# A change to a kernel

A Trainium2 kernel in raw Bass. Each change is traced through the code before it is run; then its result is given, and at the end why.

## The inputs

From the reference program:

~~~python
D_MODEL = 1024
BATCH = 1
SEQ = 128
DEPTH = 4
DEC_BATCH = 1
DEC_SEQ = 256
PAST_LEN = 128
GRID_W = 64
N_MIXERS = 3
N_GDN = (DEPTH + 2) // 3
N_GQA = (DEPTH + 1) // 3
N_MLA = DEPTH // 3
GDN_HEADS = 8
GDN_DK = 128
GDN_DV = 128
GDN_CONV = 5
GDN_CHUNK = 64
GDN_QKV = GDN_HEADS * (2 * GDN_DK + GDN_DV)
GDN_IN = GDN_QKV + GDN_HEADS * GDN_DV + 4 * GDN_HEADS
DT_MIN = 0.001
DT_MAX = 0.1
GQA_HEADS = 8
GQA_KV_HEADS = 2
GQA_GROUP = GQA_HEADS // GQA_KV_HEADS
GQA_HEAD_DIM = 128
GQA_IN = (GQA_HEADS + 2 * GQA_KV_HEADS) * GQA_HEAD_DIM
MLA_HEADS = 8
MLA_Q_LORA = 512
MLA_KV_LORA = 256
MLA_NOPE = 128
MLA_ROPE = 64
MLA_V = 128
MLA_IN = MLA_Q_LORA + MLA_KV_LORA + MLA_ROPE
N_EXPERTS = 16
N_GROUPS = 4
EXPERTS_PER_GROUP = N_EXPERTS // N_GROUPS
GROUP_SCORE_TOPK = 2
TOP_K = 2
D_EXPERT = 256
ROPE_THETA = 10000.0
Q_BLOCK = 128
ALPHA = (2 * DEPTH) ** 0.25
BETA_INIT = (8 * DEPTH) ** -0.25
NORM_EPS = 1e-6
kernel_name = "hybrid_flow_trunk_ctx_prefix_step"
~~~

The reference program's inputs, by name, type and shape:

~~~text
x_prompt: float32 [1, 128, 1024]
x_sample: float32 [1, 256, 1024]
state_gdn: float32 [1, 2, 2, 8, 128, 128]
cache_gqa_k: float32 [1, 1, 128, 2, 128]
cache_gqa_v: float32 [1, 1, 128, 2, 128]
cache_mla_ckv: float32 [1, 1, 128, 256]
cache_mla_krope: float32 [1, 1, 128, 64]
c: float32 [1, 1024]
c_ctx: float32 [1024]
w_ada: float32 [4, 1024, 6144]
b_ada: float32 [4, 6144]
ln_mix_g: float32 [4, 1024]
ln_mix_b: float32 [4, 1024]
ln_ffn_g: float32 [4, 1024]
ln_ffn_b: float32 [4, 1024]
gdn_w_in: float32 [2, 1024, 4128]
gdn_conv: float32 [2, 5, 3072]
gdn_a_log: float32 [2, 2, 8]
gdn_dt_bias: float32 [2, 2, 8]
gdn_norm_g: float32 [2, 128]
gdn_w_out: float32 [2, 1024, 1024]
gqa_w_in: float32 [1, 1024, 1536]
gqa_q_norm: float32 [1, 128]
gqa_k_norm: float32 [1, 128]
gqa_w_out: float32 [1, 1024, 1024]
mla_w_in: float32 [1, 1024, 832]
mla_q_norm: float32 [1, 512]
mla_kv_norm: float32 [1, 256]
mla_w_q_up: float32 [1, 512, 1536]
mla_w_kv_up: float32 [1, 256, 2048]
mla_w_out: float32 [1, 1024, 1024]
router_w: float32 [1024, 16]
router_b: float32 [16]
moe_w_gate: float32 [4, 16, 1024, 256]
moe_w_up: float32 [4, 16, 1024, 256]
moe_w_down: float32 [4, 16, 256, 1024]
~~~

## The kernel

This version passes the check below. Parts that the changes do not touch are left out, as marked.

~~~python
from collections import namedtuple
from contextlib import ExitStack
import numpy as np
import concourse.bass as bass
from concourse import mybir
F32 = mybir.dt.float32
F32R = mybir.dt.float32r
I32 = mybir.dt.int32
ALU = mybir.AluOpType
ACT = mybir.ActivationFunctionType
AX = mybir.AxisListType
P = 128
D = 1024
KT = D // P
CTX, LAT = 128, 256
T = CTX + LAT
# ... lines 17 to 19 left out
DEPTH = 4
# ... lines 21 to 26 left out
NE, NG, EPG = 16, 4, 4
# ... lines 28 to 38 left out
BLOCKS = 2 * NG
# ... lines 40 to 55 left out
for _p in range(3):
# ... lines 57 to 60 left out
SWEEP_TURNS = {5: 2, 11: 3, 17: 4, 19: 5, 21: 6, 23: 7}
CTXS, LATS = slice(0, CTX), slice(CTX, T)
QK_SCALE = P ** -0.5
MLA_SCALE = (P + P // 2) ** -0.5
OUT_UNITS = [UNIT] * 4
MIX_UNITS = {
    "gdn": [UNIT] * (2 * H) + OUT_UNITS,
# ... lines 68 to 74 stand in the diff
    if _x == 8:
        MOE_STEPS.append(("W", 1, 0))
    MOE_STEPS.append(("U", _x // EPG, _x % EPG))
    if _x == 0:
        MOE_STEPS.append(("W", 0, 0))
    if _x in (4, 5):
        MOE_STEPS += [("G", 1, 4 * (_x - 4) + m) for m in range(2)]
    if _late:
        MOE_STEPS.append(("S", _group, 2 * _turn))
    if _x >= 2:
        MOE_STEPS.append(("D", (_x - 2) // EPG, (_x - 2) % EPG))
    if _x in (4, 5):
        MOE_STEPS += [("G", 1, 4 * (_x - 4) + m) for m in range(2, 4)]
    if _late:
        MOE_STEPS.append(("S", _group, 2 * _turn + 1))
    if _x >= 1:
        MOE_STEPS.append(("T", (_x - 1) // EPG, (_x - 1) % EPG))
MOE_STEPS += [("D", 3, 2), ("T", 3, 3), ("D", 3, 3)] + [("S", 3, q) for q in range(4)]
MOE_UNITS = [(j, e, part) for kind, j, e in MOE_STEPS if kind in "UD" for part in ((0, 1) if kind == "U" else (2,))]
# ... lines 94 to 100 stand in the diff
        for _k in range(4 if _kind == "U" else 2):
# ... lines 102 to 107 stand in the diff
    if _kind == "W":
        _open.insert(0, ("w", _j, _e, None))
    elif _kind != "D":
        _open.append((_kind.lower(), _j, _e, None))
    elif _e == EPG - 1:
        _open.append(("y", _j, _e, None))
MOE_FOLLOW += _open
MOE_PIECES = _p
# ... lines 116 to 131 left out
        for half in range(2):
# ... lines 133 to 146 left out
    for l, kind in enumerate(KINDS):
# ... lines 148 to 176 left out
def const_table():
    c = np.zeros((P, CONST_COLS), np.float32)
    def put(name, a):
# ... lines 180 to 198 left out
    for n in (P, P // 2):
# ... lines 200 to 211 left out
        put(f"cos{n}", np.tile(np.cos(ang), (copies, 1)))
        put(f"sin{n}", np.tile(np.sin(ang), (copies, 1)))
# ... lines 214 to 231 left out
SCAN_STEPS = [(0, 0), (1, 0), (0, 1), (1, 1), (0, 2), (0, 3)]
def both_tile(t, half):
    return 3 - t if half and t else t
def scan_plan():
    plan = {}
    for r, (seg, k) in enumerate(SCAN_STEPS):
        base, size = ((CTX, LAT), (0, CTX))[seg]
        chunks = size // CHUNK
        before = SCAN_STEPS.index((seg, k - 1)) if k else None
# ... lines 241 to 266 left out
    def step(self, ins):
        ins.then_inc(self.sem, 1)
        self.n += 1
    def wait(self):
        self.eng.wait_ge(self.sem, self.base + self.n)
# ... lines 272 to 278 left out
def trunk(nc, I, O):
    unit_at, n_units = unit_plan()
    with ExitStack() as ctx:
# ... lines 282 to 299 left out
        flags = sb("flags", [P, NG, 3], I32)
        SCRATCH = 20700
        with nc.sbuf_tensor("bufo", [P, KT, T], F32) as bufo, nc.sbuf_tensor("scratch", [P, SCRATCH], F32) as scratch:
            pass
        ps = ctx.enter_context(nc.psum_tensor("ps", [P, 8, 512], F32))
# ... lines 305 to 388 left out
        e_yhi, e_ylo = sb("e_yhi", [P, D], F32R), sb("e_ylo", [P, D], F32R)
        e_put = sb("e_put", [P, 2, T], F32R)
        e_hidT = sb("e_hidT", [P, 2, 2, 2, P], F32R)
        e_hi, e_lo = sb("e_hi", [P, TT, D], F32R), sb("e_lo", [P, TT, D], F32R)
        e_pick = sb("e_pick", [P, TT, 2 * P], F32R)
        spare = bufh[:, :, :].rearrange("p k t -> p (k t)")
        e_sg, e_hid = (spare[:, o:o + 2 * DE].rearrange("p (b c) -> p b c", b=2) for o in (PIECE, PIECE + 2 * DE))
# ... lines 396 to 401 stand in the diff
        e_rs = sb("e_rs", [P, 2, TT * NE])
        rows = lnt[:, 1, :].rearrange("p (n e) -> p n e", n=8)
        e_rt = [rows[:, n, :] for n in range(8)] + [e_rs[:, n, :] for n in range(2)]
        e_sid = sb("e_sid", [P, 3, TT])
        e_cnt = sb("e_cnt", [P, NG])
        params_in, rest_in, consts_in, x_in = sems("params_in rest_in consts_in x_in")
        ring_full = [sem(f"ring_full{i}") for i in range(RING)]
        ring_free = sem("ring_free")
        cond_ready, h_act, h_dve, ax_ready, mod_ready = sems("cond_ready h_act h_dve ax_ready mod_ready")
# ... lines 411 to 434 left out
        (cs_mm, rt_part, rt_taken, rt_mm, score_ready, oh_ready, rk_mm, sid_ready, row2_mm, row2_ready, tk_mm, tk_hi, tk_lo,
         flags_ready, comb_ready) = sems(
# ... lines 437 to 440 left out
        F = moe_sems("f_")
        X = moe_sems("x_")
        x_w = sem("x_w")
        tiles_at, n_tiles = {}, 0
        for l, kind in enumerate(KINDS):
# ... lines 446 to 451 left out
        def unit(u):
            return ring[:, u % RING, :]
        def landed(eng, u, turn=0):
            eng.wait_ge(ring_full[u % RING], turn * 16 + 16 * (u // RING + 1))
# ... lines 456 to 501 left out
        def _(sp):
            first_params = PARAMS["ln_g"][0]
            sp.dma_start(par[:, 0:first_params], I["params"][:, 0:first_params]).then_inc(params_in, 16)
            def load(src, u, cols=UNIT):
                if u >= RING:
                    used(sp, u - RING)
                sp.dma_start(unit(u)[:, 0:cols], src).then_inc(ring_full[u % RING], 16)
# ... lines 509 to 517 left out
            for l, kind in enumerate(KINDS):
                u0, uo = unit_at["mix", l], unit_at["out", l]
# ... lines 520 to 556 left out
                u0 = unit_at["moe", l]
# ... lines 558 to 567 left out
        def _(pe):
# ... lines 569 to 584 left out
            def project(l, stage, first, n, rhs, banks, wait_bank, tiles=None):
                u0 = unit_at["mix" if stage == "in" else "out", l]
# ... lines 587 to 738 left out
            def gram(l, n):
# ... lines 740 to 745 left out
                for t in range(TT):
                    for half in range(2):
                        cols = slice(P * t + 64 * half, P * t + 64 * half + 64)
# ... lines 749 to 1188 left out
            def gather_piece(l, pair, m):
                at = 16 * l + 8 * pair + m
                half, q = divmod(m, 4)
                if m == 0:
                    pe.wait_ge(F["pick"], 2 * l + pair + 1)
                    pe.wait_ge(tk_hi, 2 * TT * (l + 1))
                if m == 4:
                    pe.wait_ge(tk_lo, 2 * TT * (l + 1))
                if m >= 2:
                    pe.wait_ge(F["ga_ev"], at - 1)
                out = ps[:, 5 + q % 2, :].rearrange("p (g f c) -> p g f c", g=2, f=2)
                for f in range(2):
                    ft = 2 * q + f
                    for t in range(TT):
                        last = mm(out[:, :, f, :], (e_hi, e_lo)[half][:, t, P * ft:P * ft + P], e_pick[:, t, :],
                                  start=(t == 0), stop=(t == TT - 1))
                last.then_inc(F["ga"], 1)
            def pair_weights(l, pair, comb):
                pe.wait_ge(comb_ready, l + 1)
                pe.wait_ge(row2_ready, l + 1)
# ... lines 1209 to 1214 left out
            def gather_block(n, comb_cols):
                pe.wait_ge(X["pick"], n + 1)
                for half, part in enumerate((e_hi, e_lo)):
                    for q in range(2):
                        if half:
                            pe.wait_ge(X["ga_ev"], n * 4 + q + 1)
                        for ft in range(4 * q, 4 * q + 4):
                            for t in range(TT):
                                last = mm(ps[:, 5 + q, P * (ft % 4):P * (ft % 4) + P],
                                          part[:, t, P * ft:P * ft + P], x_pick[:, t, :],
                                          start=(t == 0), stop=(t == TT - 1))
                        last.then_inc(X["ga"], 1)
                for t in range(TT):
                    last = mm(ps[:, 7, 96:100], x_pick[:, t, :].bitcast(F32), comb_cols(t),
                              start=(t == 0), stop=(t == TT - 1))
                last.then_inc(X["ga"], 1)
            def transpose_hidden(S, n, b):
                pe.wait_ge(S["hid"], n + 1)
                for m in range(2):
                    last = nc.tensor.transpose(ps[:, 2, 256 * b + P * m:256 * b + P * m + P],
                                               e_hid[:, b, P * m:P * m + P], ident)
                last.then_inc(S["tr"], 1)
# ... lines 1237 to 1242 left out
            def down(S, n, p, e, k):
                b = p % SPLITS
                pe.wait_ge(S["whi"], n + 1)
                pe.wait_ge(S["wlo"], n + 1)
                for y in range(2):
                    cols = slice(512 * y, 512 * y + 512)
                    last = split_products(ps[:, 3 + y, :], [e_hidT[:, e % 2, part, k, :] for part in range(2)],
                                          e_whi[:, b, cols], e_wlo[:, b, cols],
                                          e == 0 and k == 0, e == EPG - 1 and k == 1, S is F and p % 2 == 1 and y == 0)
                last.then_inc(S["wfree"], 1)
            def scatter_piece(S, n, q, put, banks, first_of_two):
                for ft in (2 * q, 2 * q + 1):
                    if ft % 4 == 0:
                        pe.wait_ge(S["yhi"], 2 * n + ft // 4 + 1)
                        pe.wait_ge(S["ylo"], 2 * n + ft // 4 + 1)
                    if ft >= len(banks):
                        pe.wait_ge(S["sc_ev"], n * KT + (ft - len(banks) + 1))
# ... lines 1260 to 1267 stand in the diff
                pe.wait_ge(S["whi"], n + 1)
                pe.wait_ge(S["wlo"], n + 1)
                for m in range(2):
                    kt, cols = 2 * k + m, slice(512 * m, 512 * m + 512)
                    last = split_products(ps[:, e % 2, :], [e_hs[:, j, part, kt, :] for part in range(2)],
# ... lines 1273 to 1278 stand in the diff
                    wait_h(pe, 2 * l + 1, kt)
                    g = kt % 4
                    last = mm(ps[32 * g:32 * g + 32, 4, 0:T], router_w[:, kt, :], bufh[:, kt, :],
                              start=(kt < 4), stop=(kt >= 4))
                last.then_inc(rt_part, 1)
                def token_tile(n):
                    half, t = n // TT, n % TT
# ... lines 1286 to 1299 left out
                token_tile(2)
                oh = e_rt[8][:, 0:TT * NG].rearrange("p (t g) -> p t g", t=TT)
                pe.wait_ge(oh_ready, l + 1)
                mm(ps[:, 2, 64:76], C("before"), e_rt[8][:, 0:TT * NG], start=True, stop=False, skip_group_check=True)
                mm(ps[:, 2, 68:76], ones, e_rt[8][:, 0:2 * NG], start=False, stop=False, skip_group_check=True)
                mm(ps[:, 2, 72:76], ones, e_rt[8][:, 0:NG], start=False, stop=True,
                   skip_group_check=True).then_inc(rk_mm, 1)
# ... lines 1307 to 1312 stand in the diff
                last.then_inc(rk_mm, 1)
                if ada:
                    pe.wait_ge(mod_ready, ADA_AT["mid", l] + 2)
                for t in range(TT):
# ... lines 1317 to 1358 stand in the diff
                        gather_piece(l, j, e)
                    elif kind == "W":
                        pair_weights(l, j, comb)
                    elif kind == "U":
                        if e == 0 and j % 2 == 0:
                            pe.wait_ge(F["ga_ev"], 16 * l + 8 * (j // 2) + 8)
                        for k in range(4):
                            p = MOE_PIECE_OF["U", j, e, k]
                            gate_up(F, MOE_PIECES * l + p, p, HS_OF[j], e, k)
                    elif kind == "T":
                        transpose_hidden(F, n, e % 2)
                    elif kind == "D":
                        pe.wait_ge(F["thi"], n + 1)
                        pe.wait_ge(F["tlo"], n + 1)
                        for k in range(2):
                            p = MOE_PIECE_OF["D", j, e, k]
                            down(F, MOE_PIECES * l + p, p, e, k)
# ... lines 1376 to 1381 stand in the diff
            for S in (F, X):
                pe.sem_inc(S["wfree"], SPLITS)
            pe.wait_ge(params_in, 16)
            pe.wait_ge(cond_ready, 1)
            for n in range(4):
                for x in range(2):
                    ada_unit(n, 2 * n + x, x, START_BANKS[n % 2])
            pe.wait_ge(rest_in, 16)
            for l, kind in enumerate(KINDS):
# ... lines 1391 to 1394 left out
                layer_norm(2 * l + 1, bufx, bufh, lambda k: pe.wait_ge(F["sc_ev"], KT * (NG * l + NG - 1) + k + 1),
                           ("tail", l) if l + 1 < DEPTH else None)
        @block.scalar
        def _(act):
            op = nc.scalar.activation
            a = Chain(act, chain_a)
            def copy(out, in_, **kw):
                return op(out, in_, ACT.Copy, **kw)
# ... lines 1403 to 1413 left out
            def layer_norm(n, rbuf, sqbuf, stage=None):
                op(lnr[:, 7:8], C("eps"), ACT.Sqrt)
                act.wait_ge(mean_mm, n + 1)
                copy(lnt[:, 0, :], ps[:, 5, 0:T]).then_inc(mean_taken, 1)
# ... lines 1418 to 1421 left out
                copy(lnt[:, 1, :], ps[:, 5, 0:T]).then_inc(var_taken, 1)
# ... lines 1423 to 1435 left out
            def head_raw(l, n, m):
# ... lines 1437 to 1445 left out
                copy(g_cin[:, m, 4 + CTX:4 + T], ps[:, bank, LATS]).then_inc(raw_in, 1)
# ... lines 1447 to 1483 left out
            def v_copy(l, n):
                nn = li_of[l] * H + n
                act.wait_ge(v_tr, nn + 1)
                copy(g_vt2[:, n % 2, :, :].rearrange("p t c -> p (t c)"), ps[:, 4, 0:T]).then_inc(kv_tok, 1)
# ... lines 1488 to 1502 left out
            def gdn(l):
                li = li_of[l]
                act.wait_ge(ab_mm, 2 * li + 1)
                copy(lnt[:, 0, :], ps[:, 4, 0:T]).then_inc(ab_act, 1)
# ... lines 1507 to 1530 left out
                if l:
                    act.wait_ge(ax_ready, 2 * l + 1)
# ... lines 1533 to 1537 left out
            def taken(hh, job):
                dst, bank = INVERSE_COPY[job], INVERSE[job][2]
                act.wait_ge(inv_mm, hh * JOBS + INVERSE_AT[job] + 1)
                copy(g_inv[dst].rearrange("p d t c -> p (d t c)"), ps[:, bank, 0:T // 2]).then_inc(inv_cp, 1)
            def cross_taken(hh):
                act.wait_ge(inv_mm, hh * JOBS + INVERSE_AT[13] + 1)
                copy(g_crossed.rearrange("p t c -> p (t c)"), ps[:, INVERSE[13][2], 0:TT * 32]).then_inc(inv_cp, 1)
# ... lines 1545 to 1609 left out
            def sweep(l, scale_of, fill, joint):
                a0, h0 = att_at[l], att_at[l] // TT
                act.wait_ge(ax_ready, 2 * l + 1)
# ... lines 1613 to 1617 left out
                def head_out(h):
                    act.wait_ge(pv_mm, a0 + TT * h + TT)
                    copy(bufo[:, h, :], ps[:, 4, 0:T]).then_inc(oh_ev, 1)
# ... lines 1621 to 1638 left out
            def gqa_taken(pos):
# ... lines 1640 to 1642 left out
                if t < H:
                    copy(q_qkv[:, t, :], ps[:, bank, 0:T], scale=R("gqa_q")).then_inc(raw_ev, 1)
                else:
                    copy(q_qkv[:, t, :], ps[:, bank, 0:T]).then_inc(raw_ev, 1)
# ... lines 1647 to 1652 left out
            def gqa(l):
# ... lines 1654 to 1660 left out
                for kv in range(2):
# ... lines 1662 to 1664 left out
                    copy(q_vall[:, kv, 2:4, :], src[:, 1:3, :]).then_inc(vt_ev, 1)
# ... lines 1666 to 1690 left out
            def mla(l):
                def taken(n, bank):
                    if n < 4:
                        copy(m_c[:, n, :], ps[:, bank, 0:T], scale=R("mla_q")[:, n:n + 1]).then_inc(raw_ev, 1)
                    else:
                        copy(m_c[:, n, :], ps[:, bank, 0:T]).then_inc(raw_ev, 1)
# ... lines 1697 to 1702 left out
                copy(m_kr, ps[:, 2, 0:T]).then_inc(raw_ev, 1)
# ... lines 1704 to 1726 left out
            def gathered_piece(l, pair, m):
                at = 16 * l + 8 * pair + m
                half, q = divmod(m, 4)
                act.wait_ge(F["ga"], at + 1)
                slots = e_hs[:, 0:2] if pair == 0 else e_hs[:, 0:3:2]
                copy(slots[:, :, half, 2 * q:2 * q + 2, :].rearrange("p g f c -> p g (f c)"),
                     ps[:, 5 + q % 2, :].rearrange("p (g c) -> p g c", g=2)).then_inc(F["ga_ev"], 1)
            def gathered_block(n):
                for half in range(2):
                    for q in range(2):
                        act.wait_ge(X["ga"], n * 5 + 2 * half + q + 1)
                        copy(e_hs[:, 0, half, 4 * q:4 * q + 4, :].rearrange("p k c -> p (k c)"),
                             ps[:, 5 + q, :]).then_inc(X["ga_ev"], 1)
            def split_high(S, n, p, w):
                act.wait_ge(S["wfree"], n + 1)
                copy(e_whi[:, p % SPLITS, :], w).then_inc(S["whi"], 1)
            def gate_silu(S, used_pieces, e):
                act.wait_ge(S["wfree"], used_pieces)
                op(e_sg[:, e % 2, :], ps[:, e % 2, 0:DE], ACT.Silu).then_inc(S["sg"], 1)
            def hidden_t(S, n, e):
                act.wait_ge(S["tr"], n + 1)
                b = e % 2
                copy(e_hidT[:, b, 0, :, :].rearrange("p f c -> p (f c)"),
                     ps[:, 2, 256 * b:256 * b + 256]).then_inc(S["thi"], 1)
# ... lines 1751 to 1757 stand in the diff
                act.wait_ge(rt_mm, l + 1)
                op(e_rt[0], ps[:, 2, 0:TT * NE], ACT.Sigmoid).then_inc(score_ready, 1)
                for n in range(2 * TT):
                    half, t = n // TT, n % TT
# ... lines 1762 to 1769 stand in the diff
                    with act.Fori(0, NG) as g:
                        for b in range(2):
                            n = g * 2 + (2 * NG * l + b)
                            more = act.value_load(flags[0:1, g, b:b + 1], min_val=0, max_val=1)
                            with act.If(more > 0):
                                gathered_block(n)
                                for e in range(EPG):
                                    before = n * (EPG * PIECES) + SPLITS
                                    for k in range(PIECES):
# ... lines 1779 to 1782 left out
                                        if p:
                                            act.wait_ge(X["wlo"], n * (EPG * PIECES) + p)
                                        src = I["moe"][g * EPG + (NE * l + e), :, k * PIECE:(k + 1) * PIECE]
                                        act.dma_start(spare[:, 0:PIECE], src).then_inc(x_w, 16)
                                        act.wait_ge(x_w, (n * (EPG * PIECES) + (p + 1)) * 16)
                                        split_high(X, n * (EPG * PIECES) + p, p, spare[:, 0:PIECE])
                                y_high(X, n * (EPG * PIECES) + (SPLITS + EPG * PIECES))
                                act.wait_ge(X["sc_ev"], n * KT + KT)
                                copy(e_sg[:, 0, 0:1], C("eps"))
                            with act.Else():
                                act.sem_inc(X["ga_ev"], 4)
                                act.sem_inc(X["whi"], EPG * PIECES)
                                act.sem_inc(X["sg"], EPG)
                                act.sem_inc(X["thi"], EPG)
                                act.sem_inc(X["yhi"], 2)
                                act.sem_inc(x_w, 16 * EPG * PIECES)
                with act.Else():
                    act.sem_inc(X["ga_ev"], BLOCKS * 4)
                    act.sem_inc(X["whi"], BLOCKS * EPG * PIECES)
                    act.sem_inc(X["sg"], BLOCKS * EPG)
# ... lines 1803 to 1825 stand in the diff
               ACT.Silu).then_inc(cond_ready, 1)
            act.wait_ge(x_in, 16)
            act.wait_ge(mod_ready, 2)
            first_modulated(0, 4)
            act.wait_ge(mod_ready, 4)
            first_modulated(4, H_ACT)
            act.wait_ge(rest_in, 16)
# ... lines 1833 to 1839 left out
        def _(dve):
            V = nc.vector
            v = Chain(dve, chain_v)
            tt_, ts_, stt = V.tensor_tensor, V.tensor_scalar, V.scalar_tensor_tensor
# ... lines 1844 to 1864 left out
            def residual(l, src, rbuf, ready):
                dve.wait_ge(ax_ready, 2 * l + 1)
# ... lines 1867 to 1872 left out
            def layer_norm(n, rbuf, stage=None):
# ... lines 1874 to 1876 left out
                else:
                    dve.wait_ge(F["sc_ev"], KT * NG * (n // 2 + 1))
                for q in range(4):
                    tiles = rbuf[:, 2 * q:2 * q + 2, :]
                    tt_(tiles, tiles, spread(ps[:, 6, 0:T], 2), ALU.subtract).then_inc(centred, 1)
# ... lines 1882 to 1884 left out
                V.reciprocal(lnr[:, 4:4 + TT], lnr[:, 0:TT]).then_inc(root_ready, 1)
                dve.wait_ge(centred, 4 * n + 4)
                dve.wait_ge(root_all, n + 1)
                for k in range(KT):
                    tt_(bufo[:, k, :], rbuf[:, k, :], ps[:, 6, 0:T], ALU.mult).then_inc(normed, 1)
# ... lines 1890 to 1903 left out
            def gdn(l):
# ... lines 1905 to 1928 left out
                ts_(g_all[:, 2, :, :], g_tmp[:, 0, :, :], -1.0, None, ALU.mult).then_inc(cum_ready, 1)
# ... lines 1930 to 1989 left out
            def k_reciprocal(l, n, part):
                nn = li_of[l] * H + n
                dve.wait_ge(nrm_dev, nn + 1)
                cols = slice(P * part, P * part + P)
                v.step(V.reciprocal(g_kr[:, cols], g_kr[:, cols]))
            def k_scale(l, n):
# ... lines 1996 to 1999 left out
                tt_(k, k, g_kr, ALU.mult).then_inc(qk_ready, 1)
            def strictly_before(l, n):
# ... lines 2002 to 2007 left out
                tt_(g_n, g_n, both(products[:, :, 64:P]), ALU.mult).then_inc(n_done, 1)
# ... lines 2009 to 2024 left out
            def o_reciprocal(l, h, part):
                hh = li_of[l] * H + h
                dve.wait_ge(o_dev, hh + 1)
                cols = slice(P * part, P * part + P)
                v.step(V.reciprocal(g_ro[:, cols], g_ro[:, cols]))
            def o_scale(l, h):
# ... lines 2031 to 2036 left out
                tt_(bufo[:, h, :], g_o, bufo[:, h, :], ALU.mult).then_inc(head_done, 1)
            def blocks_turned(l, n):
                nn = li_of[l] * H + n
                dve.wait_ge(nd_done, 2 * nn + 1)
                V.transpose(flat("ndt"), flat("nd")).then_inc(inv_x, 1)
# ... lines 2042 to 2102 left out
            def scan(l, h):
# ... lines 2104 to 2112 left out
                def states(r):
                    for d in range(2):
# ... lines 2115 to 2117 left out
                        if s.first and s.seg:
                            if hh:
                                dve.wait_ge(st_out, hh * 16)
                            V.tensor_copy(state, ps[:, s.bank, 3 * P:4 * P]).then_inc(s_done, 1)
                            continue
                        if s.before is not None:
                            dve.wait_ge(s_done, hh * 10 + S_ORDER[s.before, d] + 1)
# ... lines 2125 to 2158 left out
            def sweep(l, joined, scale_of, joint):
                a0 = att_at[l]
                def weights(n):
# ... lines 2162 to 2173 left out
                    ts_(pb, pb, a_st[:, n % 2, 3:4], None, ALU.mult).then_inc(p_done, 1)
# ... lines 2175 to 2183 left out
            def rotate(dst, x, bank, rows, cos, sin, before):
                if before:
                    dve.wait_ge(rot_done, before)
# ... lines 2187 to 2193 left out
            def gqa_pair_ready(p):
# ... lines 2195 to 2199 left out
                V.reciprocal(roots, roots).then_inc(at_normed, 1)
            def gqa(l):
# ... lines 2202 to 2208 left out
                for kv in range(2):
                    V.tensor_copy(q_kall[:, kv, 0:CTX], q_qkv[:, H + kv, CTXS]).then_inc(own_ready, 1)
# ... lines 2211 to 2218 left out
            def mla(l):
# ... lines 2220 to 2233 left out
                for n in range(2):
                    V.tensor_copy(m_ckv[:, n, 0:CTX], m_c[:, 4 + n, CTXS]).then_inc(own_ready, 1)
                    V.tensor_copy(m_ckv[:, n, P + PAST:NK], m_c[:, 4 + n, LATS]).then_inc(own_ready, 1)
# ... lines 2237 to 2241 left out
                V.reciprocal(m_root, m_root).then_inc(at_normed, 1)
# ... lines 2243 to 2247 left out
            def route(l):
                ada = l < DEPTH - 1
                score, sel, t1, t2, t3, o1, o2, comb, oh, m3 = e_rt
# ... lines 2251 to 2255 left out
                hi = t1[:, 0:24].rearrange("p (g a) -> p g a", a=2)
                lo = t2[:, 0:24].rearrange("p (g a) -> p g a", a=2)
# ... lines 2258 to 2281 left out
                one_hot(ohg, gs, NG, C("first4"), m3[:, 0:TT]).then_inc(oh_ready, 1)
                dve.wait_ge(oh_ready, l + 1)
                def low_part(n):
                    half, t = n // TT, n % TT
                    cols = slice(512 * half, 512 * half + 512)
                    dve.wait_ge(tk_hi, 2 * TT * l + n + 1)
                    tt_(e_lo[:, t, cols], ps[:, TOKEN_BANKS[n % len(TOKEN_BANKS)], :], e_hi[:, t, cols].bitcast(F32),
                        ALU.subtract).then_inc(tk_lo, 1)
# ... lines 2290 to 2293 left out
                dve.wait_ge(rk_mm, 2 * l + 1)
                rank = ps[:, 2, 64:76].rearrange("p (t g) -> p t g", t=TT)
                slot = t1[:, 0:12].rearrange("p (t g) -> p t g", t=TT)
                v.step(tt_(slot, rank, spread(C("group_off"), TT), ALU.add))
                v.wait()
                v.step(tt_(slot, slot, ohg, ALU.mult))
                v.wait()
# ... lines 2301 to 2314 stand in the diff
                v.step(tt_(tmp4, sel4, wide(oh[:, 0:TT * NG], EPG), ALU.mult))
                v.step(ts_(m3[:, 16:16 + TT * NG], oh[:, 0:TT * NG], BIG, -BIG, ALU.mult, ALU.add))
                v.wait()
                v.step(tt_(tmp4, tmp4, wide(m3[:, 16:16 + TT * NG], EPG), ALU.add))
                v.wait()
                v.step(one_hot(as16(o1), as16(t2), NE, C("first16"), m3[:, 0:TT]))
                v.wait()
# ... lines 2322 to 2327 left out
                v.step(tt_(o1, o1, score, ALU.mult))
                v.wait()
                v.step(V.tensor_reduce(m3[:, 0:TT], as16(o1), AX.X, ALU.add))
                v.wait()
                v.step(V.reciprocal(m3[:, 3:3 + TT], m3[:, 0:TT]))
                v.wait()
                v.step(tt_(as16(comb), as16(o1), wide(m3[:, 3:3 + TT], NE), ALU.mult))
# ... lines 2335 to 2341 stand in the diff
                    v.wait()
                for t in range(TT):
                    last = ts_(e_pick[:, t, :], C("iota"), e_sid[:, 2 * pair, t:t + 1], None, ALU.is_equal)
                last.then_inc(F["pick"], 1)
            def pick_block(column):
                base = C("block_base")[:, bass.ds(column, 1)]
                v.step(ts_(e_sid[:, 1, :], e_sid[:, 0, :], base, None, ALU.subtract))
# ... lines 2349 to 2353 left out
            def put_back(j):
                ts_(e_put[:, j % 2, :], e_sidrow, C("block_slot")[:, j:j + 1], None, ALU.is_equal)
# ... lines 2356 to 2359 left out
            def block_weights(n):
                dve.wait_ge(X["ga"], n * 5 + 5)
# ... lines 2362 to 2368 left out
            def split_low(S, n, p, w):
                b = p % SPLITS
                dve.wait_ge(S["whi"], n + 1)
                return tt_(e_wlo[:, b, :], w, e_whi[:, b, :].bitcast(F32), ALU.subtract)
            def hidden_low(S, n, e):
                dve.wait_ge(S["thi"], n + 1)
                b = e % 2
                tt_(e_hidT[:, b, 1, :, :], ps[:, 2, 256 * b:256 * b + 256].rearrange("p (f c) -> p f c", f=2),
                    e_hidT[:, b, 0, :, :].bitcast(F32), ALU.subtract).then_inc(S["tlo"], 1)
            def y_low(S, n):
# ... lines 2379 to 2385 stand in the diff
                    for seg, cols in enumerate((CTXS, LATS)):
# ... lines 2387 to 2397 stand in the diff
                    with dve.Fori(0, NG) as g:
                        v.enter(g, 4)
                        for b in range(2):
                            n = g * 2 + (2 * NG * l + b)
                            more = dve.value_load(flags[0:1, g, b:b + 1], min_val=0, max_val=1)
                            before = v.n
                            with dve.If(more > 0):
                                pick_block(g * 2 + (NG + b))
                                block_weights(n)
                                for e in range(EPG):
                                    for k in range(PIECES):
# ... lines 2409 to 2412 left out
                                        split_low(X, n * (EPG * PIECES) + p, p, spare[:, 0:PIECE]).then_inc(X["wlo"], 1)
# ... lines 2414 to 2416 left out
                                dve.wait_ge(X["sc_ev"], n * KT + KT)
                                V.memset(e_cnt[:, 0:1], 0.0)
                            with dve.Else():
                                dve.sem_inc(chain_v, v.n - before)
                                dve.sem_inc(X["pick"], 1)
                                dve.sem_inc(X["wlo"], EPG * PIECES)
                                dve.sem_inc(X["tlo"], EPG)
                                dve.sem_inc(X["hid"], EPG)
                                dve.sem_inc(X["ylo"], 2)
                                dve.sem_inc(X["sc_ev"], KT)
                    v.leave(NG)
                with dve.Else():
                    dve.sem_inc(chain_v, v.n - before_all[1])
                    dve.sem_inc(X["pick"], BLOCKS)
                    dve.sem_inc(X["wlo"], BLOCKS * EPG * PIECES)
                    dve.sem_inc(X["tlo"], BLOCKS * EPG)
                    dve.sem_inc(X["hid"], BLOCKS * EPG)
# ... lines 2434 to 2439 stand in the diff
                        w = unit(unit_at["moe", l] + p // 2)[:, PIECE * (p % 2):PIECE * (p % 2) + PIECE]
                        split_low(F, MOE_PIECES * l + p, p, w).then_inc(F["wlo"], 1)
                    elif kind == "w":
# ... lines 2443 to 2448 stand in the diff
                        hidden_low(F, n, e)
# ... lines 2450 to 2455 stand in the diff
                        if e == 3 and j < 2:
                            put_back(j + 2)
            dve.wait_ge(params_in, 16)
            for s in (1, 4):
                rows = b_ada[:, :, KT * s:KT * s + 2 * KT]
                v.step(ts_(rows, rows, 1.0, None, ALU.add))
            v.wait()
# ... lines 2463 to 2478 left out
        def _(pool):
            G = nc.gpsimd
            p = Chain(pool, chain_p)
            def scale_residual(n):
                if n == 0:
# ... lines 2484 to 2486 left out
                    last.then_inc(ax_ready, 1)
# ... lines 2488 to 2492 left out
                last.then_inc(ax_ready, 1)
            def next_scales(n):
                l, which = (n + 1) // 2, (n + 1) % 2
                if l < DEPTH:
# ... lines 2497 to 2504 left out
                    G.tensor_tensor(gb[:, 1, :, :], gb[:, 1, :, :], rows[:, 0, :, :], ALU.add).then_inc(gb_ready, 1)
                else:
                    G.memset(h_gb[:, 0, 0, 0, 0:1], 0.0).then_inc(gb_ready, 1)
            def gdn(l):
# ... lines 2509 to 2513 left out
                G.memset(g_cin, 0.0).then_inc(pad_zero, 1)
# ... lines 2515 to 2525 left out
            def output_sum(l, h):
                hh = li_of[l] * H + h
                pool.wait_ge(o_sq, hh + 1)
                G.tensor_tensor(g_osq, g_osq, g_qsq[:, h % 2, :], ALU.add).then_inc(o_sum, 1)
# ... lines 2530 to 2556 left out
            def head_start(l, n):
# ... lines 2558 to 2568 left out
                G.tensor_tensor(near, near, spare, ALU.add).then_inc(nd_done, 1)
# ... lines 2570 to 2572 left out
                G.tensor_tensor(far, far, x, ALU.add).then_inc(nd_done, 1)
                pool.wait_ge(nd_done, 2 * nn + 2)
                G.tensor_tensor(x, near, spread(C("cid"), 2 * TT), ALU.add).then_inc(x1_done, 1)
# ... lines 2576 to 2607 left out
def layout(x_prompt, x_sample, state_gdn, cache_gqa_k, cache_gqa_v, cache_mla_ckv, cache_mla_krope,
# ... lines 2609 to 2636 left out
    gate_up = np.concatenate([gate, up], axis=3).transpose(0, 2, 1, 3).reshape(DEPTH * NE, P, -1)
    down = moe_w_down.reshape(DEPTH * NE, 2, P, D).transpose(0, 2, 1, 3).reshape(DEPTH * NE, P, -1)
# ... lines 2639 to 2674 left out
~~~

## The check

Each version is built for the chip and then run in the instruction-level simulator with its race detector on. The run must end, and the outputs must be finite and agree with the reference within bounds. A version can fail by a data race, a semaphore race, a deadlock, NaN or inf, wrong values, a read of memory that it has not written, or a refusal by the build. The simulator fills memory that was never written with NaN and refuses most reads of bytes that still belong to an earlier tile.

## Change 1, to the kernel above

~~~diff
--- before.py
+++ after.py
@@ -68,7 +68,7 @@
     "gqa": [UNIT] * 6 + OUT_UNITS,
     "mla": [UNIT] * 3 + [KT * P] + [3 * 4 * P, 2 * 4 * P] * 4 + OUT_UNITS,
 }
-MOE_STEPS = [("G", 0, m) for m in range(8)]
+MOE_STEPS = []
 for _x in range(NE):
     _group, _turn = divmod(_x - 6, EPG)
     _late = _x >= 6 and _turn < 2
@@ -94,7 +94,7 @@
 PIECE = UNIT // 2
 PIECES = EXPERT // PIECE
 SPLITS = 3
-MOE_FOLLOW, MOE_PIECE_OF = [], {}
+MOE_FOLLOW, MOE_PIECE_OF = [("g", 0, m, None) for m in range(4)], {}
 _open, _p = [], 0
 for _kind, _j, _e in MOE_STEPS:
     if _kind in "UD":
@@ -102,6 +102,9 @@
             MOE_FOLLOW.append(("P", _j, _e, _p))
             MOE_PIECE_OF[_kind, _j, _e, _k] = _p
             _p += 1
+            if _p == 1:
+                MOE_FOLLOW.append(("r", 0, 0, None))
+                MOE_FOLLOW += [("g", 0, _m, None) for _m in range(4, 8)]
             if _k == 1:
                 MOE_FOLLOW += _open
                 _open = []
@@ -396,6 +399,7 @@
         e_hs = sb("e_hs", [P, 3, 2, KT, P], F32R)
         x_pick = e_hs[:, 2, 0, 0:TT, :]
         x_put = e_hs[:, 2, 1, 0:TT, :].rearrange("p a b -> p (a b)")
+        x_yhi, x_ylo = (e_hs[:, 1, half, :, :].rearrange("p k c -> p (k c)") for half in range(2))
         e_whi, e_wlo = sb("e_whi", [P, SPLITS, PIECE], F32R), sb("e_wlo", [P, SPLITS, PIECE], F32R)
         e_cs = sb("e_cs", [P, 2, EPG])
         e_sidrow = lnt[:, 0, :]
@@ -1260,8 +1264,9 @@
                     elif first_of_two is not None:
                         pe.wait_ge(S["sc_ev"], first_of_two)
                     b = banks[ft % len(banks)]
-                    mm(ps[:, b, 0:T], e_yhi[:, P * ft:P * ft + P], put, start=True, stop=False)
-                    mm(ps[:, b, 0:T], e_ylo[:, P * ft:P * ft + P], put,
+                    hi, lo = (e_yhi, e_ylo) if S is F else (x_yhi, x_ylo)
+                    mm(ps[:, b, 0:T], hi[:, P * ft:P * ft + P], put, start=True, stop=False)
+                    mm(ps[:, b, 0:T], lo[:, P * ft:P * ft + P], put,
                        start=False, stop=True).then_inc(S["sc"], 1)
             def gate_up(S, n, p, j, e, k):
                 b = p % SPLITS
@@ -1273,6 +1278,45 @@
                                           e_whi[:, b, cols], e_wlo[:, b, cols], kt == 0, kt == KT - 1,
                                           S is F and p % 2 == 1 and m == 0)
                 last.then_inc(S["wfree"], 1)
+            def crowded_blocks(l, comb):
+                pe.wait_ge(flags_ready, l + 1)
+                crowded = pe.value_load(flags[0:1, 0, 2:3], min_val=0, max_val=1)
+                with pe.If(crowded > 0):
+                    pe.wait_ge(F["yhi"], 2 * NG * (l + 1))
+                    pe.wait_ge(F["ylo"], 2 * NG * (l + 1))
+                    pe.wait_ge(F["sc_ev"], KT * (NG * (l + 1) - 1))
+                    with pe.Fori(0, NG) as g:
+                        for b in range(2):
+                            n = g * 2 + (2 * NG * l + b)
+                            more = pe.value_load(flags[0:1, g, b:b + 1], min_val=0, max_val=1)
+                            with pe.If(more > 0):
+                                gather_block(n, lambda t: comb[:, t, bass.ds(g * EPG, EPG)])
+                                pe.wait_ge(X["ga_ev"], n * 4 + 4)
+                                for e in range(EPG):
+                                    for k in range(PIECES):
+                                        p = PIECES * e + k
+                                        if k < 4:
+                                            gate_up(X, n * (EPG * PIECES) + p, p, 0, e, k)
+                                        else:
+                                            if k == 4:
+                                                transpose_hidden(X, n * EPG + e, e % 2)
+                                                pe.wait_ge(X["thi"], n * EPG + (e + 1))
+                                                pe.wait_ge(X["tlo"], n * EPG + (e + 1))
+                                            down(X, n * (EPG * PIECES) + p, p, e, k - 4)
+                                for q in range(4):
+                                    scatter_piece(X, n, q, x_put, (5, 6), None)
+                                pe.wait_ge(X["sc_ev"], n * KT + KT)
+                                pe.nop()
+                            with pe.Else():
+                                pe.sem_inc(X["ga"], 5)
+                                pe.sem_inc(X["tr"], EPG)
+                                pe.sem_inc(X["wfree"], EPG * PIECES)
+                                pe.sem_inc(X["sc"], KT)
+                with pe.Else():
+                    pe.sem_inc(X["ga"], BLOCKS * 5)
+                    pe.sem_inc(X["tr"], BLOCKS * EPG)
+                    pe.sem_inc(X["wfree"], BLOCKS * EPG * PIECES)
+                    pe.sem_inc(X["sc"], BLOCKS * KT)
             def moe(l):
                 ada = l < DEPTH - 1
                 for kt in range(KT):
@@ -1307,6 +1351,8 @@
                 token_tile(3)
                 token_tile(4)
                 token_tile(5)
+                for m in range(4):
+                    gather_piece(l, 0, m)
                 pe.wait_ge(sid_ready, l + 1)
                 for t in range(TT):
                     last = mm(ps[:, 2, 80:84], ones, oh[:, t, :], start=(t == 0), stop=(t == TT - 1))
@@ -1317,42 +1363,9 @@
                     last = mm(ps[:, 7, P + P * t:2 * P + P * t], e_sid[:, 0, t:t + 1].to_broadcast([P, P]), ident,
                               start=True, stop=True)
                 last.then_inc(row2_mm, 1)
+                for m in range(4, 8):
+                    gather_piece(l, 0, m)
                 comb = e_rt[7].rearrange("p (t e) -> p t e", t=TT)
-                pe.wait_ge(flags_ready, l + 1)
-                crowded = pe.value_load(flags[0:1, 0, 2:3], min_val=0, max_val=1)
-                with pe.If(crowded > 0):
-                    with pe.Fori(0, NG) as g:
-                        for b in range(2):
-                            n = g * 2 + (2 * NG * l + b)
-                            more = pe.value_load(flags[0:1, g, b:b + 1], min_val=0, max_val=1)
-                            with pe.If(more > 0):
-                                gather_block(n, lambda t: comb[:, t, bass.ds(g * EPG, EPG)])
-                                pe.wait_ge(X["ga_ev"], n * 4 + 4)
-                                for e in range(EPG):
-                                    for k in range(PIECES):
-                                        p = PIECES * e + k
-                                        if k < 4:
-                                            gate_up(X, n * (EPG * PIECES) + p, p, 0, e, k)
-                                        else:
-                                            if k == 4:
-                                                transpose_hidden(X, n * EPG + e, e % 2)
-                                                pe.wait_ge(X["thi"], n * EPG + (e + 1))
-                                                pe.wait_ge(X["tlo"], n * EPG + (e + 1))
-                                            down(X, n * (EPG * PIECES) + p, p, e, k - 4)
-                                for q in range(4):
-                                    scatter_piece(X, n, q, x_put, (5, 6), None)
-                                pe.wait_ge(X["sc_ev"], n * KT + KT)
-                                pe.nop()
-                            with pe.Else():
-                                pe.sem_inc(X["ga"], 5)
-                                pe.sem_inc(X["tr"], EPG)
-                                pe.sem_inc(X["wfree"], EPG * PIECES)
-                                pe.sem_inc(X["sc"], KT)
-                with pe.Else():
-                    pe.sem_inc(X["ga"], BLOCKS * 5)
-                    pe.sem_inc(X["tr"], BLOCKS * EPG)
-                    pe.sem_inc(X["wfree"], BLOCKS * EPG * PIECES)
-                    pe.sem_inc(X["sc"], BLOCKS * KT)
                 for kind, j, e in MOE_STEPS:
                     n = NE * l + EPG * j + e
                     if kind == "G":
@@ -1376,6 +1389,8 @@
                     else:
                         n = NG * l + j
                         if e == 0:
+                            if j == NG - 1:
+                                crowded_blocks(l, comb)
                             pe.wait_ge(F["ga_ev"], 16 * l + 16)
                         scatter_piece(F, n, e, e_put[:, j % 2, :], (6, 0, 1, 2) if j == NG - 1 else (5, 6),
                                       n * KT if n else None)
@@ -1751,7 +1766,7 @@
             def y_high(S, used_pieces):
                 act.wait_ge(S["wfree"], used_pieces)
                 for y in range(2):
-                    copy(e_yhi[:, 512 * y:512 * y + 512], ps[:, 3 + y, :]).then_inc(S["yhi"], 1)
+                    copy((e_yhi if S is F else x_yhi)[:, 512 * y:512 * y + 512], ps[:, 3 + y, :]).then_inc(S["yhi"], 1)
             def moe(l):
                 act.wait_ge(rt_part, l + 1)
                 copy(lnt[:, 1, :], ps[:, 4, 0:T]).then_inc(rt_taken, 1)
@@ -1762,8 +1777,26 @@
                     act.wait_ge(tk_mm, 2 * TT * l + n + 1)
                     copy(e_hi[:, t, 512 * half:512 * half + 512], ps[:, TOKEN_BANKS[n % len(TOKEN_BANKS)], :])\
                         .then_inc(tk_hi, 1)
-                act.wait_ge(row2_mm, l + 1)
-                copy(e_sidrow, ps[:, 7, P:P + T]).then_inc(row2_ready, 1)
+                u0 = unit_at["moe", l]
+                for kind, j, e, p in MOE_FOLLOW:
+                    n = NE * l + EPG * j + e
+                    before = MOE_PIECES * l + SPLITS
+                    if kind == "P":
+                        u = u0 + p // 2
+                        if p % 2 == 0:
+                            landed(act, u)
+                        split_high(F, MOE_PIECES * l + p, p, unit(u)[:, PIECE * (p % 2):PIECE * (p % 2) + PIECE])
+                    elif kind == "r":
+                        act.wait_ge(row2_mm, l + 1)
+                        copy(e_sidrow, ps[:, 7, P:P + T]).then_inc(row2_ready, 1)
+                    elif kind == "g":
+                        gathered_piece(l, j, e)
+                    elif kind == "u":
+                        gate_silu(F, before + MOE_PIECE_OF["U", j, e, 3] + 1, e)
+                    elif kind == "t":
+                        hidden_t(F, n, e)
+                    elif kind == "y":
+                        y_high(F, before + MOE_PIECE_OF["D", j, e, 1] + 1)
                 act.wait_ge(flags_ready, l + 1)
                 crowded = act.value_load(flags[0:1, 0, 2:3], min_val=0, max_val=1)
                 with act.If(crowded > 0):
@@ -1803,23 +1836,6 @@
                     act.sem_inc(X["thi"], BLOCKS * EPG)
                     act.sem_inc(X["yhi"], 2 * BLOCKS)
                     act.sem_inc(x_w, BLOCKS * 16 * EPG * PIECES)
-                u0 = unit_at["moe", l]
-                for kind, j, e, p in MOE_FOLLOW:
-                    n = NE * l + EPG * j + e
-                    before = MOE_PIECES * l + SPLITS
-                    if kind == "P":
-                        u = u0 + p // 2
-                        if p % 2 == 0:
-                            landed(act, u)
-                        split_high(F, MOE_PIECES * l + p, p, unit(u)[:, PIECE * (p % 2):PIECE * (p % 2) + PIECE])
-                    elif kind == "g":
-                        gathered_piece(l, j, e)
-                    elif kind == "u":
-                        gate_silu(F, before + MOE_PIECE_OF["U", j, e, 3] + 1, e)
-                    elif kind == "t":
-                        hidden_t(F, n, e)
-                    elif kind == "y":
-                        y_high(F, before + MOE_PIECE_OF["D", j, e, 1] + 1)
             act.wait_ge(params_in, 16)
             copies = [P, KT, 16, 2]
             op(silc[:, :, :].rearrange("p k (o s) -> p k o s", s=2), cond.rearrange("p k (o s) -> p k o s", o=1).to_broadcast(copies),
@@ -2301,14 +2317,6 @@
                 V.tensor_reduce(e_sid[:, 0, :], slot, AX.X, ALU.add).then_inc(sid_ready, 1)
                 dve.wait_ge(sid_ready, l + 1)
                 pick_pair(0)
-                dve.wait_ge(rk_mm, 2 * l + 2)
-                v.step(V.tensor_copy(e_cnt[:, :], ps[:, 2, 80:84]))
-                v.wait()
-                for b in range(2):
-                    ts_(flags[:, :, b], e_cnt[:, :], float(P * (b + 1)), None, ALU.is_gt)
-                v.step(V.tensor_reduce(m3[:, 46:47], e_cnt[:, :], AX.X, ALU.max))
-                v.wait()
-                ts_(flags[:, 0, 2:3], m3[:, 46:47], float(P), None, ALU.is_gt).then_inc(flags_ready, 1)
                 for n in range(2, 2 * TT):
                     low_part(n)
                 sel4, tmp4 = sel.rearrange("p (n e) -> p n e", e=EPG), t2.rearrange("p (n e) -> p n e", e=EPG)
@@ -2335,7 +2343,16 @@
                 v.wait()
                 V.tensor_copy(m3[:, 40:41], comb[:, 0:1]).then_inc(comb_ready, 1)
                 dve.wait_ge(comb_ready, l + 1)
-                dve.wait_ge(row2_ready, l + 1)
+            def crowded_flags(l):
+                m3 = e_rt[9]
+                dve.wait_ge(rk_mm, 2 * l + 2)
+                v.step(V.tensor_copy(e_cnt[:, :], ps[:, 2, 80:84]))
+                v.wait()
+                for b in range(2):
+                    ts_(flags[:, :, b], e_cnt[:, :], float(P * (b + 1)), None, ALU.is_gt)
+                v.step(V.tensor_reduce(m3[:, 46:47], e_cnt[:, :], AX.X, ALU.max))
+                v.wait()
+                ts_(flags[:, 0, 2:3], m3[:, 46:47], float(P), None, ALU.is_gt).then_inc(flags_ready, 1)
             def pick_pair(pair):
                 if pair:
                     v.step(ts_(e_sid[:, 2, :], e_sid[:, 0, :], -2.0 * T * pair, None, ALU.add))
@@ -2379,7 +2396,8 @@
                 for y in range(2):
                     dve.wait_ge(S["yhi"], 2 * n + y + 1)
                     cols = slice(512 * y, 512 * y + 512)
-                    tt_(e_ylo[:, cols], ps[:, 3 + y, :], e_yhi[:, cols].bitcast(F32), ALU.subtract).then_inc(S["ylo"], 1)
+                    hi, lo = (e_yhi, e_ylo) if S is F else (x_yhi, x_ylo)
+                    tt_(lo[:, cols], ps[:, 3 + y, :], hi[:, cols].bitcast(F32), ALU.subtract).then_inc(S["ylo"], 1)
             def scattered(S, l, n, q, banks):
                 for ft in (2 * q, 2 * q + 1):
                     dve.wait_ge(S["sc"], n * KT + ft + 1)
@@ -2387,11 +2405,7 @@
                         last = stt(bufx[:, ft, cols], ps[:, banks[ft % len(banks)], cols], mrow(l, 5, ft, seg),
                                    bufx[:, ft, cols], ALU.mult, ALU.add)
                     last.then_inc(S["sc_ev"], 1)
-            def moe(l):
-                route(l)
-                dve.wait_ge(ax_ready, 2 * l + 2)
-                put_back(0)
-                put_back(1)
+            def crowded_blocks(l):
                 crowded = dve.value_load(flags[0:1, 0, 2:3], min_val=0, max_val=1)
                 before_all = (v.base, v.n)
                 with dve.If(crowded > 0):
@@ -2434,6 +2448,8 @@
                     dve.sem_inc(X["ylo"], 2 * BLOCKS)
                     dve.sem_inc(X["sc_ev"], BLOCKS * KT)
                 dve.wait_ge(X["sc_ev"], KT * BLOCKS * (l + 1))
+            def moe(l):
+                route(l)
                 for kind, j, e, p in MOE_FOLLOW:
                     n = NE * l + EPG * j + e
                     if kind == "P":
@@ -2443,6 +2459,11 @@
                         pair_weights(l, j)
                         if j == 0:
                             pick_pair(1)
+                            dve.wait_ge(row2_ready, l + 1)
+                            dve.wait_ge(ax_ready, 2 * l + 2)
+                            put_back(0)
+                            put_back(1)
+                            crowded_flags(l)
                     elif kind == "u":
                         hidden(F, n, j % 2, e)
                     elif kind == "t":
@@ -2450,6 +2471,8 @@
                     elif kind == "y":
                         y_low(F, NG * l + j)
                     elif kind == "s":
+                        if e == 0 and j == NG - 1:
+                            crowded_blocks(l)
                         if e == 0 and l + j:
                             dve.wait_ge(F["sc_ev"], KT * (NG * l + j))
                         scattered(F, l, NG * l + j, e, (6, 0, 1, 2) if j == NG - 1 else (5, 6))
~~~

### Trace

1. Hunks, in order.
 - `MOE_STEPS` starts empty.
 - `MOE_FOLLOW` starts with g 0..3. After piece 0 it takes "r" and g 4..7.
 - `x_yhi, x_ylo` alias `e_hs` slot 1.
 - `scatter_piece`, `y_high` and `y_low` pick the x names for S = X.
 - PE: `crowded_blocks` is a function, called before S(3,0). G(0,0..3) runs after token_tile(5), and G(0,4..7) after the row2 products (banks 5 and 6).
 - ACT: the follow loop runs before the crowded part. The `row2_mm` wait and `e_sidrow` copy move to "r".
 - DVE: `crowded_flags` leaves `route` for "w" of j=0, with the `row2_ready` and `ax_ready` waits and `put_back(0/1)`. The crowded part goes before "s" (3,0).

2. Can the new start deadlock? PE issues G0..3. At m=0 it waits `F["pick"]` and `tk_hi` = 6(l+1). The pick comes from `pick_pair(0)`, after `sid_ready` and the first `rk_mm`. DVE no longer waits for the second `rk_mm` inside `route`. ACT finishes six `tk_hi` copies and enters g0..g3. At m=2 PE waits `ga_ev` 16l+1, supplied by g0, and at m=3 16l+2. PE then issues the counts and row2. ACT does P0 and then "r". P0 needs `wfree`, which was pre-incremented by `SPLITS` = 3. At G4 PE waits `tk_lo` 6(l+1), which `low_part(2..5)` supplies without a PE wait beyond token tiles already issued. No cycle is visible.

3. Are the follow lists consistent? Pieces 0..3 are U(0,0). `_p == 1` holds once, after piece 0, giving P0, r, g4..g7, P1, P2, P3. `_open` is then [u00], and W inserts w in front. After P4, P5 the list takes w, u00. PE does U(0,0) after `ga_ev` 16l+8, which g7 supplies before P1. Piece 1 is needed only after that. P4 needs the release of p1, and PE gives it. Then W waits `row2_ready`, given by r. The middle is unchanged in relative order. The last part is P for D(3,3), t33, y3, s30..s33, matching T(3,3), D(3,3), S(3,0..3) on PE.

4. Do early gathers collide with token tiles in banks 5/6? `TOKEN_BANKS` is left out. Earlier G0 followed `flags_ready`, which DVE raised before `low_part(2..5)`, and G0 had no `tk_lo` wait. Tiles 2..5 therefore had the same exposure to bank 5 in the non-crowded path. Tiles 0 and 1 concern omitted lines ahead of the rank wait. The printed lines show no new overlap.

5. The counts sit in bank 2, columns 80:84, and are now read late. What could overwrite them? `transpose_hidden` with b=0 writes columns 0:256, after `F["hid"]` n+1. That increment comes from DVE `hidden` at "u", which follows "w" and hence `crowded_flags`. Meanwhile PE is in U(0,1) on bank 1. G of pair 1 is in 5/6 and D in 3/4. The read is covered by `rk_mm` 2l+2, and the overwrite by `hid`. Bank 2 is also free of a collision by the same order.

6. The `ax_ready` wait moved after six `split_low` calls. What was it protecting? `residual` and the ACT attention code wait on `ax_ready` before touching `bufx` or writing `bufo`, so Pool's scaling appears to read `bufo` and write `bufx`. The overlay reserves 12288 B for bufo and 82800 B for scratch. The MoE allocations begin with e_yhi 4096, e_ylo 4096, e_put 3072 and e_hidT 4096 B, and their tail of 1024 B can reach past or into `bufo`'s end. First writers: `e_put` in `put_back`, after the wait; `e_hidT` after `tr`, after `hid`, which DVE raises after the wait; `e_yhi` later still. ACT does write `e_sg`, in `bufh`, possibly before `ax_ready`: `gate_silu` needs only piece 3. That matters only if Pool's scaling reads `bufh`. Lines 2484 to 2492 are left out, and the printed waits point to `bufo`.

7. `put_back` reads `e_sidrow`. It now follows `row2_ready`, waited in "w". The DVE `pair_weights` before it depends on the PE product, and PE `pair_weights` itself waits `row2_ready`. `bufx` is first touched by "s", long after `ax_ready`.

8. Crowded part, state on entry. DVE enters after y3: `y_low` waited `yhi`, which ACT raised after `wfree` covered D(3,3), so every PE piece of the layer is finished. `pick_block` may then overwrite `e_hs` slot 2, which group 3 used. ACT enters after `y_high`, so `e_whi` is free. PE waits `yhi`/`ylo` 8(l+1) before banks 3 and 4 are rewritten, and `sc_ev` 8(4l+3) before 5 and 6. For l=0 that is 8, 8 and 24, all reached before DVE enters its part. The ACT piece DMA targets `spare[0:PIECE]`, disjoint from `e_sg` and `e_hid`.

9. Does X destroy F's last result? `e_yhi`/`e_ylo` stay intact, since X writes slot 1 halves: [P, 8, 128] flattened to [P, 1024], F32R, legal for matmul and ACT/DVE writes. Groups 0 and 2 use slot 0, group 3 slot 2, so slot 1 is dead. `x_pick`/`x_put` are in slot 2 and the gathered tokens in slot 0; no overlap. The next block rewrites slot 1 only after ACT waited `X["sc_ev"]` n*8+8. On layer l+1 the slots are refilled after `F["ga"]`, behind PE's own X reads.

10. After X, PE scatters F group 3 into banks 6, 0, 1, 2. PE waited X `sc_ev` for the block, which covers all evictions. In the not-crowded case the Else branches add the same totals as before (5, 4, 24, 8 per block), and DVE's `X["sc_ev"]` wait is self-supplied.

11. Flags: DVE's own `value_load` now follows waits on its own `F["sc_ev"]` for j=1 and 2, later than the flag writes. PE and ACT wait `flags_ready` l+1. The next layer's write follows ACT's `tk_hi` of that layer, after ACT's load. `m3[46]` and `e_cnt` are DVE-only and chained; `m3` is re-bound to `e_rt[9]`.

12. Forecast: no fault follows from the printed lines. The riskiest new access is ACT's early `e_sg` write against Pool's scaling; it closes if Pool reads `bufo`, as the `ax_ready` waits before `bufo` writes indicate. The late count read in bank 2 is closed by `hidden` coming after `crowded_flags`. A pass is expected, with a race as the remaining risk.

Verdict before the run: it passes the check (chance of passing: 77 in 100).

### Result

The version passed the check. It also gave the right result on a Trainium2 chip.

## Why change 1 passed

A near version failed with a data race:

~~~text
RaceCondition: Single-core race (core 0)
WRITE(e_put) without proper synchronization with prior op READ(bufo) which is Pool instruction #155, but this WRITE is only synchronized with Pool instructions through #149.
Prior Instruction I-32814 :  PL TensorScalarPtr wait:S[normed]>=6 out=[dt.float32@bufx_set+1920:[[3072, 128], [1, 384]]] in=[dt.float32@bufo_set+1920:[[3072, 128], [1, 384]], dt.float32@x_gb_set+5:[[128, 128], [1, 1]], dt.float32@x_gb_set+69:[[128, 128], [1, 1]]] op0=AluOpType.mult reverse0=False op1=AluOpType.add reverse1=False apply_transpose=False is_tensor_scalar_addr=False is_scalar_tensor_tensor=False is_tensor_tensor_scan=False negate_second_output=False 
[cut]
~~~

From that version to this one:

~~~diff
--- before.py
+++ after.py
@@ -2461,8 +2461,8 @@
                             pick_pair(1)
                             dve.wait_ge(row2_ready, l + 1)
+                            dve.wait_ge(ax_ready, 2 * l + 2)
                             put_back(0)
                             put_back(1)
                             crowded_flags(l)
-                            dve.wait_ge(ax_ready, 2 * l + 2)
                     elif kind == "u":
                         hidden(F, n, j % 2, e)
~~~

The tightest place is where `put_back(0)` and `put_back(1)` now stand. They write `e_put`, whose bytes overlap `bufo`, and Pool's residual scaling still reads `bufo` to fill `bufx`. The change moves both calls out of the start of DVE's `moe` into the "w" branch for j = 0, and carries `dve.wait_ge(ax_ready, 2 * l + 2)` with them, directly in front of `put_back(0)`. That wait holds DVE until Pool has finished scaling, so the write of `e_put` follows the read.

The near version had the same lines, with the wait placed after `crowded_flags(l)`. Its run reports `WRITE(e_put)` against `READ(bufo)` by Pool instruction #155, while DVE was synchronized only through #149. The Pool instruction shown writes `bufx` and reads `bufo_set+1920`, in a row of 3072 elements (12288 B) per partition, tile k = 5 of 1536 B (offset 7680 B). The overlap of the two buffers and the missing order come from the message; the rule that the wait must stand before the first write comes from the message and the code together.

For the flags, `dve.wait_ge(rk_mm, 2 * l + 2)` still precedes the read of `ps[:, 2, 80:84]`, and `crowded_flags(l)` precedes `hidden`, whose `F["hid"]` lets PE transpose into bank 2.

The trace in hindsight. The forecast was right. Step 6 decided it: it asked what `ax_ready` protects, named `bufo` under the MoE buffers, and found "`e_put` in `put_back`, after the wait". The near version's message confirms that Pool reads `bufo` and writes `bufx`, so the doubt in steps 6 and 12 about `e_sg` in `bufh` is settled for this Pool read. Step 6 is right that "The overlay reserves 12288 B for bufo": `[P, KT, T]` in F32 is 8 * 384 * 4 = 12288 B. Its "tail of 1024 B" for the MoE allocations does not follow from the printed sizes: the four it lists sum to 15360 B, which is 3072 B more than `bufo`, and where they start is not printed. Steps 4 and 6 rested on left-out lines: `TOKEN_BANKS` and Pool's scaling.

To carry over. When writes to a buffer that overlaps another engine's source are moved, check that the wait for that engine's last read moves too and stands before the first of the writes.
